# A change to a kernel

A Trainium2 kernel in Tile for eight cores. Each change is traced through the code before it is run; then its result is given, and at the end why.

## The inputs

From the reference program:

~~~python
D_MODEL = 1024
BATCH = 1
SEQ = 256
DEPTH = 2
GRID_W = 64
CTX_LEN = 256
N_MOD = 9
RET_HEADS = 4
RET_DK = 256
RET_DV = 512
RET_CHUNK = 128
ATT_HEADS = 8
ATT_KV_HEADS = 2
ATT_HD = 128
Q_BLOCK = 128
FFN_DIM = 2816
ROPE_THETA = 10000.0
EPS = 1e-6
N_RET = (DEPTH + 1) // 2
N_ATT = DEPTH // 2
ADA_SCALE = 0.5
kernel_name = "hybrid_retention_gqa_macaron_dit"
F32 = jnp.float32
_drawn_inputs = setup_float32
def setup_float32(seed: int = 0) -> dict:
    key = jax.random.key(0)
    ks = jax.random.split(key, 20)
    D = D_MODEL
    nrm = lambda k, shp, fan: jax.random.normal(k, shp, F32) * fan ** -0.5
    ret_in = RET_HEADS * (2 * RET_DK + 2 * RET_DV)
    att_in = (ATT_HEADS + 2 * ATT_KV_HEADS) * ATT_HD
    base = jnp.log(-jnp.log1p(-(2.0 ** (-5.0 - jnp.arange(RET_HEADS, dtype=F32)))))
    return {
        "x": jax.random.normal(ks[0], (BATCH, SEQ, D), F32),
        "c": jax.random.normal(ks[1], (BATCH, D), F32),
        "ctx": jax.random.normal(ks[2], (BATCH, CTX_LEN, D), F32),
        "c_ctx": jax.random.normal(ks[3], (D,), F32),
        "ada_w": nrm(ks[4], (DEPTH, D, N_MOD * D), D) * ADA_SCALE,
        "ada_b": 0.01 * jax.random.normal(ks[5], (DEPTH, N_MOD * D), F32),
        "norm_g": 1.0 + 0.02 * jax.random.normal(ks[6], (DEPTH, 3, D), F32),
        "ffn_w1": nrm(ks[7], (DEPTH, 2, D, 2 * FFN_DIM), D),
        "ffn_w2": nrm(ks[8], (DEPTH, 2, FFN_DIM, D), FFN_DIM),
        "ret_w_in": nrm(ks[9], (N_RET, D, ret_in), D),
        "ret_w_out": nrm(ks[10], (N_RET, RET_HEADS * RET_DV, D), RET_HEADS * RET_DV),
        "ret_decay_f": base[None] + 0.01 * jax.random.normal(ks[11], (N_RET, RET_HEADS), F32),
        "ret_decay_b": base[None] + 0.01 * jax.random.normal(ks[12], (N_RET, RET_HEADS), F32),
        "att_w_qkv": nrm(ks[13], (N_ATT, D, att_in), D),
        "att_w_o": nrm(ks[14], (N_ATT, ATT_HEADS * ATT_HD, D), ATT_HEADS * ATT_HD),
        "att_q_gain": 1.0 + 0.02 * jax.random.normal(ks[15], (N_ATT, ATT_HD), F32),
        "att_k_gain": 1.0 + 0.02 * jax.random.normal(ks[16], (N_ATT, ATT_HD), F32),
        "final_g": 1.0 + 0.02 * jax.random.normal(ks[17], (D,), F32),
    }
def setup_float32(seed=0):
    import zlib
    import numpy as np
    out = dict(_drawn_inputs(seed))
    spreads = {}
    factors = {'ada_b': 4.237, 'norm_g': 5.705, 'att_q_gain': 8.0, 'att_k_gain': 8.0, 'final_g': 2.869}
    for name, (base, spread) in spreads.items():
        noise = np.random.default_rng([zlib.crc32(name.encode()), seed]).standard_normal(out[name].shape)
        drawn = base * np.exp(spread * noise) if base else spread * noise
        out[name] = __import__('jax').numpy.asarray(drawn.astype(out[name].dtype))
    for name, factor in factors.items():
        out[name] = (out[name] * factor).astype(out[name].dtype)
    return out
def setup_inputs():
    return {k: jnp.asarray(v).astype(jnp.bfloat16) for k, v in setup_float32(0).items()}
~~~

## The kernel

This version passes the check below. Parts that the changes do not touch are left out, as marked.

~~~python
import numpy as np
import concourse.bass as bass
from concourse import mybir
BF = mybir.dt.bfloat16
F16 = mybir.dt.float16
F32 = mybir.dt.float32
ALU = mybir.AluOpType
AF = mybir.ActivationFunctionType
ALL = ("core_a", "core_b", "hbm")
T = 256
EPS = 1e-6
HSC = 2.0 ** -5
OSC = 2.0 ** -8
def input_shard_spec():
    return {
        "x": (None, None, ALL),
        "ctx": (None, None, ALL),
        "c": (None, ALL),
        "c_ctx": (ALL,),
        "ada_w": (None, ALL, None),
        "norm_g": (None, None, ALL),
        "final_g": (ALL,),
# ... lines 23 to 45 left out
class Order:
    def __init__(self):
        self.now, self.gens, self.flags = 0.0, [], {}
    def spawn(self, gen, prio, ready=None, flag=None):
        self.gens.append([self.now if ready is None else ready, prio, gen, flag, False])
    def set_prio(self, prio):
        self.cur[1] = prio
    def up(self, name):
        return name in self.flags and self.flags[name] <= self.now
    def raise_flag(self, name, after=0.0):
        self.flags[name] = self.now + after
    def run(self):
        while self.gens:
            best = None
            for g in self.gens:
                t = g[0]
                if g[3] is not None:
                    if g[3] not in self.flags:
                        continue
                    t = max(t, self.flags[g[3]])
                key = (max(t, self.now), g[1] - 100 * g[4])
                if best is None or key < best[0]:
                    best = (key, g)
            assert best is not None, [(g[1], g[3]) for g in self.gens]
            (t, _), g = best
            self.now = t
            self.cur = g
            try:
                r = next(g[2])
            except StopIteration:
                self.gens.remove(g)
                continue
            self.now += r[0]
            g[0] = self.now + r[1]
            g[3] = r[2] if len(r) > 2 else None
            g[4] = len(r) > 3
def kernel(tc, ins, outs):
    nc = tc.nc
    with tc.manual_schedule():
        _kernel(tc, nc, ins, outs[0])
def _kernel(tc, nc, ins, out):
    V, S, G, PE, SP = nc.vector, nc.scalar, nc.gpsimd, nc.tensor, nc.sync
# ... lines 88 to 97 left out
    GRP = [list(range(8))]
    MM = 0.125
    with tc.sbuf_pool(name="w", bufs=1) as wp, tc.sbuf_pool(name="st", bufs=1) as st, \
            tc.sbuf_pool(name="tmp", bufs=2) as tp, \
            tc.psum_pool(name="ps", bufs=6) as pp, tc.psum_pool(name="pt", bufs=2) as pq:
        def psum(w=512, dt=F32):
            return pp.tile([128, w], dt, name="ps", tag="ps")
        def psmall(w, dt=F32):
            return pq.tile([128, w], dt, name="pt", tag="pt")
        NR = 29
        rows = st.tile([64, 128], BF, name="rows")
        V.memset(rows[0:2, :], 0.0)
        xin = [st.tile([128, 2, 128], BF, name=f"xin{s}") for s in range(2)]
        ids = st.tile([128, 256], F16, name="ids")
        dec = st.tile([128, 2], BF, name="dec")
        pm = st.tile([128, 8], F32, name="pm")
        ident, rotm = ids[:, 0:128], ids[:, 128:256]
        ada = [wp.tile([128, 9 * 1024], BF, name=f"ada{l}") for l in range(2)]
        w1 = [[None, None], [None, None]]
        w2 = [[None, None], [None, None]]
        for l, f in ((0, 0), (0, 1), (1, 0)):
            w1[l][f] = wp.tile([128, 8, 704], BF, name=f"w1_{l}{f}")
            w2[l][f] = wp.tile([128, 3, 1024], BF, name=f"w2_{l}{f}")
        wri = wp.tile([128, 8, 1024], BF, name="wri")
        wro = wp.tile([128, 2, 1024], BF, name="wro")
        cs = st.tile([128, 2, 256], F16, name="cs")
        ccol = st.tile([128, 2], BF, name="ccol")
        dtab = st.tile([128, 3, 512], BF, name="dtab")
        zero1 = st.tile([128, 1], F32, name="zero1")
        V.memset(zero1[:], 0.0)
        dum = st.tile([128, 1], F32, name="dum")
# ... lines 129 to 141 left out
        S.dma_start(out=dec[:, 1:2], in_=ins["ret_decay_b"][:, :].to_broadcast([128, 1]))
        S.dma_start(out=dtab[:, 2, :], in_=d_dm[:, :])
        SP.dma_start(out=rows[26:27, :], in_=ins["final_g"][:].unsqueeze(0))
        SP.dma_start(out=rows[27:28, :], in_=ins["att_q_gain"][:, :])
        SP.dma_start(out=rows[28:29, :], in_=ins["att_k_gain"][:, :])
        pend = []
        def load(dst, src, depth=2, after=None):
            i = SP.dma_start(out=dst, in_=src)
            if after is not None or len(pend) >= depth:
                tc.add_manual_dep(i.ins, after.ins.name if after is not None else pend[-depth], mybir.DependencyInfo(
                    mybir.DependencyClass.Sync, mybir.DependencyReason.DATA), reason="pace the weight loads")
            pend.append(i.ins.name)
        def load_w1(l, f, gs=(0, 1), khs=(0, 1), after=None):
            v = ins["ffn_w1"][l, f, :, :].rearrange("(k p) (g n) -> p k g n", p=128, g=2)
            for g in gs:
                for kh in khs:
                    load(w1[l][f][:, 4 * kh:4 * kh + 4, 352 * g:352 * g + 352],
                         v[:, 4 * kh:4 * kh + 4, g, bass.ds(pid * 352, 352)],
                         after=after)
        def load_w2(l, f, after=None):
            v = ins["ffn_w2"][l, f, :, :]
            load(w2[l][f][:, 0:2, :], v[0:256, :].rearrange("(k p) n -> p k n", p=128), after=after)
            load(w2[l][f][0:96, 2, :], v[256:352, :])
        def load_ret():
            v = ins["ret_w_in"][0, :, :].rearrange("(k p) n -> p k n", p=128)
            hd = pid // 2
            load(wri[:, :, 256:512], v[:, :, bass.ds(hd * 256 + 1024, 256)])
            load(wri[:, :, 0:256], v[:, :, bass.ds(hd * 256, 256)])
            load(wri[:, :, 512:768], v[:, :, bass.ds(pid * 256 + 2048, 256)])
            load(wri[:, :, 768:1024], v[:, :, bass.ds(pid * 256 + 4096, 256)])
            load(cs[:], d_ret[:, :, :])
        load_w1(0, 0, gs=(0,), khs=(0,))
        def load_ada(l, j0, j1):
            for j in range(j0, j1):
                load(ada[l][:, 1024 * j:1024 * j + 1024], ins["ada_w"][l, :, 1024 * j:1024 * j + 1024])
        def early_loads(after):
            load_w2(0, 0, after=after)
            load_ada(0, 3, 9)
            load_ret()
            load(pm[:], d_pid[bass.ds(pid, 1), :, :].rearrange("o p f -> (o p) f"))
            load(wro[:], ins["ret_w_out"][0, :, :].rearrange("(k p) n -> p k n", p=128))
            load_w1(0, 1)
            load_w2(0, 1)
            load_ada(1, 0, 9)
            load_w1(1, 0)
            load_w2(1, 0)
        lt = wp.tile([128, 8192], BF, name="wri2", tag="wri")
        wqk = lt[:, 0:3072].rearrange("p (k n) -> p k n", k=8)
        wao = lt[:, 3072:4096]
        csa = st.tile([128, 2, 256], F32, name="csa", tag="csa")
        lt = wp.tile([128, 9 * 1024], BF, name="late", tag="ada0")
        w1[1][1] = lt[:, 0:5632].rearrange("p (k n) -> p k n", k=8)
        w2[1][1] = lt[:, 5632:8704].rearrange("p (k n) -> p k n", k=3)
        def late_loads():
            v = ins["att_w_qkv"][0, :, :].rearrange("(k p) n -> p k n", p=128)
            kv = pid // 4
            load(wqk[:, :, 128:256], v[:, :, bass.ds(kv * 128 + 1024, 128)])
            load(wqk[:, :, 256:384], v[:, :, bass.ds(kv * 128 + 1280, 128)])
            load(wqk[:, :, 0:128], v[:, :, bass.ds(pid * 128, 128)])
            load(wao, ins["att_w_o"][0, :, :])
            load(csa[:], d_att[:, :, :])
            load_w1(1, 1)
            load_w2(1, 1)
        H = [st.tile([128, 8, T + 1], F16, name=f"H{s}") for s in range(2)]
        R = [st.tile([128, 8, T], F16, name=f"R{s}") for s in range(2)]
        FO = R[1]
        NSUM = 14
        SU = [st.tile([128, 8, 2], F32, name=f"SU{i}") for i in range(NSUM)]
        MJ = [(0, 0, 3), (0, 3, 9), (1, 0, 9)]
        RM = [st.tile([128, 8, 2 * (j1 - j0)], F32, name=f"RM{i}") for i, (l, j0, j1) in enumerate(MJ)]
        nsum = [0]
        od = Order()
        ones_b = st.tile([128, 1], BF, name="ones_b")
        V.memset(ones_b[:], 1.0)
        cols = st.tile([128, NR], F32, name="cols")
        identb = st.tile([128, 128], BF, name="identb")
        sc4 = st.tile([128, 4], BF, name="sc4")
        scf = st.tile([128, 2], F32, name="scf")
# ... lines 220 to 223 left out
        X = [st.tile([128, T], F32, name=f"X{s}") for s in range(2)]
        mod = st.tile([128, 18, 2], F32, name="mod")
        gsc = st.tile([128, 6, 2], F32, name="gsc")
        gat = st.tile([128, 6, 2], F32, name="gat")
        gw = st.tile([128, 6], F32, name="gw")
        V.memset(gw[:], 0.5)
        V.memset(gw[:, 1:5:3], 1.0)
        with tc.collective(replica_groups=GRP, shared_outs=[t[:] for t in H + R + SU + RM], sems=44) as cc:
            sems = list(cc.sems)
            def gather(dst, src):
                sem = sems.pop(0)
                inc = cc.remote_dma_broadcast_einops(dst, src, remote_sem=sem, repeat="R p f -> S p R f")
                cc.wait_inc(sem, inc, acquire=[dst])
            def alltoall(dst, src):
                sem = sems.pop(0)
                inc = cc.remote_dma_broadcast_einops(dst, src, remote_sem=sem, rearrange="R p S f -> S p R f")
                cc.wait_inc(sem, inc, acquire=[dst])
            def modulation(i):
                l, j0, j1 = MJ[i]
                n = j1 - j0
                p = psmall(32 * n)
                for j in range(j0, j1):
                    for r in range(8):
                        o = (j - j0) * 8 + r
                        PE.matmul(p[:, 4 * o:4 * o + 4], lhsT=ada[l][:, 1024 * j + 128 * r:1024 * j + 128 * r + 128],
                                  rhs=sc4[:], start=True, stop=True)
                    if i:
                        yield (0.5, 0.0)
                lo = tp.tile([128, 8 * n, 2], F32, name="mlo", tag="mlo", bufs=1)
                src = tp.tile([128, 8, 2 * n], F32, name="msrc", tag=f"msrc{i}", bufs=1)
                pv = p[:].rearrange("p (o q) -> p o q", q=4)
                V.tensor_copy(lo[:], pv[:, :, 2:4])
                w = V.tensor_tensor(src[:].rearrange("p r (j s) -> p r j s", s=2),
                                pv[:, :, 0:2].rearrange("p (j r) s -> p r j s", r=8),
                                lo[:].rearrange("p (j r) s -> p r j s", r=8), op=ALU.add)
                alltoall(RM[i][:], src[:])
                if i == 0:
                    load_w1(0, 0, gs=(0,), khs=(1,), after=w)
                    load_w1(0, 0, gs=(1,))
                yield (0.0, 2.0)
                mj = mod[:, 9 * l + j0:9 * l + j1, :]
                V.tensor_reduce(mj, RM[i][:].rearrange("p r (j s) -> p j s r", s=2), axis=mybir.AxisListType.X, op=ALU.add)
                V.tensor_tensor(mj, mj, cols[:, 2 + 9 * l + j0:2 + 9 * l + j1].unsqueeze(2).to_broadcast([128, n, 2]),
                                op=ALU.add)
                sets = {0: ((0, 1),), 1: ((1, 3),), 2: ((3, 6),)}[i]
                for k, e in sets:
                    V.scalar_tensor_tensor(gsc[:, k:e, :], mod[:, 3 * k + 1:3 * e:3, :], 1.0,
                                           cols[:, 20 + k:20 + e].unsqueeze(2).to_broadcast([128, e - k, 2]),
                                           op0=ALU.add, op1=ALU.mult)
                    V.tensor_tensor(gat[:, k:e, :], mod[:, 3 * k + 2:3 * e:3, :],
                                    gw[:, k:e].unsqueeze(2).to_broadcast([128, e - k, 2]), op=ALU.mult)
                od.raise_flag(f"mod{i}")
            nhalf = st.tile([128, 2], F32, name="nhalf")
            V.memset(nhalf[:], -0.5)
            epst = {}
            def eps_tile(v):
                if v not in epst:
                    epst[v] = st.tile([128, 1], F32, name=f"eps{len(epst)}")
                    V.memset(epst[v][:], v)
                return epst[v][:]
            for e in (EPS * HSC * HSC / 8, EPS * OSC * OSC / 2, EPS):
                eps_tile(e)
            def rsqrt(v, name, dt=F16):
                r = st.tile([128, 2], dt, name=name)
                G.tensor_tensor(r[:], v, nhalf[:], op=ALU.pow)
                return r
            def bcast_tok(r, n, name):
                pb = psmall(128 * n)
                for b in range(n):
                    PE.matmul(pb[:, 128 * b:128 * b + 128], lhsT=r[:, b:b + 1].to_broadcast([128, 128]),
                              rhs=ident, start=True, stop=True)
                rb = tp.tile([128, 128 * n], F32, name=name, tag="rb%d" % n, bufs=4)
                S.activation(rb[:], pb[:], AF.Copy)
                return rb
            def send_sums(sq_list, scale, eps):
# ... lines 299 to 305 left out
                own = st.tile([128, 2], F32, name=f"own{i}")
# ... lines 307 to 312 left out
            def token_total(i, masked=False):
                tot = st.tile([128, 2], F32, name=f"tot{i}")
                src = SU[i][:].rearrange("p r b -> p b r")
                if masked:
                    sel = st.tile([128, 2, 8], F32, name=f"sel{i}")
                    V.tensor_tensor(sel[:], src, pm[:].unsqueeze(1).to_broadcast([128, 2, 8]), op=ALU.mult)
                    src = sel[:]
                V.tensor_reduce(tot[:], src, axis=mybir.AxisListType.X, op=ALU.add)
                return tot
            def norm(s, n):
                src = tp.tile([128, T + 1], F16, name="hsrc", tag="hsrc%d" % s)
                if n:
                    S.activation(src[:, 0:T], X[s][:], AF.Copy, scale=gsc[:, n, s:s + 1])
                else:
                    w = V.tensor_scalar(src[:, 0:T], X[s][:], gsc[:, n, s:s + 1], None, op0=ALU.mult)
                    if s == 0:
                        early_loads(w)
                i = 9 * (n // 3) + 3 * (n % 3)
                V.tensor_copy(src[:, T:T + 1], mod[:, i, s:s + 1])
                gather(H[s][:], src[:])
                key = f"rbc{s}{n}"
                res[key] = []
                if n:
                    sq = tp.tile([128, T], BF, name="xsq", tag="xsq")
                    S.activation(sq[:], X[s][:], AF.Square)
                    od.spawn(close(key, sq, None), -100, ready=od.now + 2.5)
                    yield (0.0, 5.0)
                else:
                    od.spawn(close(key, None, first_sums[s]), -100, ready=od.now + 2.0)
                    yield (0.0, 3.5)
                return key
            res = {}
            def close(key, sq, i):
                if sq is not None:
                    i = norm_sums(sq)
                    yield (0.1, 2.4)
                tot = token_total(i)
                r = rsqrt(tot[:], f"r{i}")
                yield (0.0, 1.1)
                res[key] += [r, bcast_tok(r, 2, "rbc")]
                od.raise_flag(key, 0.4)
            first_sums = {}
            def norm_sums(sq):
                return send_sums([sq[:]], HSC * HSC / 1024.0, EPS * HSC * HSC / 8)
            def reduce_add(s, n, pe=False):
                g = gat[:, n, s:s + 1]
                if pe:
                    p = psum(T)
                    for k in range(8):
                        PE.matmul(p[:], lhsT=ident, rhs=R[s][:, k, :], start=(k == 0), stop=(k == 7))
                    V.scalar_tensor_tensor(X[s][:], p[:], g, X[s][:], op0=ALU.mult, op1=ALU.add)
                    return
                a = tp.tile([128, 4, T], F16, name="ra", tag="ra", bufs=1)
                b = tp.tile([128, 2, T], F16, name="rb_", tag="rb_", bufs=1)
                V.tensor_tensor(a[:], R[s][:, 0:4, :], R[s][:, 4:8, :], op=ALU.add)
                V.tensor_tensor(b[:], a[:, 0:2, :], a[:, 2:4, :], op=ALU.add)
                for h in range(2):
                    V.scalar_tensor_tensor(X[s][:], b[:, h, :], g, X[s][:], op0=ALU.mult, op1=ALU.add)
            def project_out(s, lhs, rhs, scale=None):
                n = len(lhs)
                src = tp.tile([128, 8, T], F16, name="ysrc", tag="ysrc", bufs=1)
                ps = []
                for q in range(4):
                    p = psum(512)
                    ps.append(p)
                    for a in range(n - 1):
                        PE.matmul(p[:, 0:T], lhsT=lhs[a](2 * q), rhs=rhs[a], start=(a == 0), stop=False)
                    yield ((n - 1) * MM, 0.0)
                sc = None
                for q in range(4):
                    p = ps[q]
                    PE.matmul(p[:, 0:T], lhsT=lhs[n - 1](2 * q), rhs=rhs[n - 1], start=False, stop=True)
                    for a in range(n):
                        PE.matmul(p[:, T:2 * T], lhsT=lhs[a](2 * q + 1), rhs=rhs[a], start=(a == 0), stop=(a == n - 1))
                    if scale is not None and sc is None:
                        yield (0.0, 0.0, scale[0])
                        sc = scale[1][0]
                    dst = src[:, 2 * q:2 * q + 2, :]
                    pv = p[:].rearrange("p (d t) -> p d t", d=2)
                    if sc is not None:
                        V.tensor_tensor(dst, pv, sc[:].unsqueeze(1).to_broadcast([128, 2, T]), op=ALU.mult)
                    elif q == 1:
                        V.tensor_copy(dst, pv)
                    else:
                        S.activation(dst, pv, AF.Copy)
                    yield ((n + 1) * MM, 0.0)
                alltoall(R[s][:], src[:])
            def ffn(s, l, f, fin):
                a_sb = tp.tile([128, 3, T], F16, name="a_sb", tag="a_sb")
                HT = ((0, 128), (1, 128), (2, 96))
                pend_, late = [], []
                def evacuate(ht, hp, acc):
                    rbc = res[fin][1]
                    tg = tp.tile([128, T], F32, name="tg", tag="tg", bufs=3)
                    tu = tp.tile([128, T], F16, name="tu", tag="tu", bufs=3)
                    bb = tp.tile([128, 2], F32, name="bb", tag="bb", bufs=3)
                    V.tensor_tensor(tg[0:hp, :], acc[0][0:hp, 0:T], rbc[0:hp, :], op=ALU.mult)
                    S.activation(bb[0:hp, 0:1], acc[0][0:hp, T:T + 1], AF.Copy)
                    S.activation(tg[0:hp, :], tg[0:hp, :], AF.Silu, bias=bb[0:hp, 0:1])
                    V.tensor_tensor(tu[0:hp, :], acc[1][0:hp, 0:T], rbc[0:hp, :], op=ALU.mult)
                    S.activation(bb[0:hp, 1:2], acc[1][0:hp, T:T + 1], AF.Copy)
                    if late:
                        late.pop()()
                    late.append(lambda: V.scalar_tensor_tensor(a_sb[0:hp, ht, :], tu[0:hp, :], bb[0:hp, 1:2],
                                                               tg[0:hp, :], op0=ALU.add, op1=ALU.mult))
                for ht, hp in HT:
                    acc = []
                    for g in range(2):
                        p = psum(T + 1)
                        c0 = 352 * g + 128 * ht
                        for k in range(8):
                            PE.matmul(p[0:hp, :], lhsT=w1[l][f][:, k, c0:c0 + hp], rhs=H[s][:, k, :],
                                      start=(k == 0), stop=(k == 7))
                        acc.append(p)
                        yield (8 * MM, 0.0)
                    pend_.append((ht, hp, acc))
                    if ht and not od.up(fin):
                        yield (0.0, 0.0, fin)
                    while pend_ and od.up(fin):
                        evacuate(*pend_.pop(0))
                late.pop()()
                yield (0.0, 1.2)
                W = w2[l][f]
                yield from project_out(s, [lambda o, ht=ht, hp=hp: W[0:hp, ht, 128 * o:128 * o + 128] for ht, hp in HT],
                                       [a_sb[0:hp, ht, :] for ht, hp in HT])
            def values(s, W, c0, width, r, name, v):
                pb = psum(width)
                for k in range(8):
                    PE.matmul(pb[:], lhsT=H[s][:, k, T:T + 1].to_broadcast([128, 128]),
                              rhs=W[:, k, c0:c0 + width], start=(k == 0), stop=(k == 7))
                bv = tp.tile([128, width], F32, name="bv", tag="bv")
                S.activation(bv[:], pb[:], AF.Copy)
                rf = tp.tile([128, 2], F32, name="rf", tag="rf", bufs=4)
                V.tensor_copy(rf[:], r[:])
                yield (8 * MM * width / 256, 0.0)
                for b in range(2):
                    p = psum(width)
                    for k in range(8):
                        PE.matmul(p[:], lhsT=H[s][:, k, 128 * b:128 * b + 128], rhs=W[:, k, c0:c0 + width],
                                  start=(k == 0), stop=(k == 7))
                    V.scalar_tensor_tensor(v[:, b, :], p[:], rf[:, b:b + 1], bv[:], op0=ALU.mult, op1=ALU.add)
                    yield (8 * MM * width / 256, 0.0)
            def proj_mm(s, W, c0):
                p = psum(T + 1)
                for k in range(8):
                    PE.matmul(p[:], lhsT=W[:, k, c0:c0 + 128], rhs=H[s][:, k, :], start=(k == 0), stop=(k == 7))
                return p
            def proj_ev(p, rbc):
                u = tp.tile([128, T], F32, name="pu", tag="pu", bufs=3)
                b = tp.tile([128, 1], F32, name="pb", tag="pb", bufs=8)
                V.tensor_tensor(u[:], p[:, 0:T], rbc[:], op=ALU.mult)
                S.activation(b[:], p[:, T:T + 1], AF.Copy)
                return u, b
            mxx = st.tile([128, 2, 256], F32, name="mxx")
            mxc = st.tile([128, 2, 256], F32, name="mxc")
            def masks():
                lnk = float(np.log(OSC / 16.0))
                lg = st.tile([128, 2], F32, name="lg")
                bias = st.tile([128, 3], F32, name="mbias")
                nlb = st.tile([128, 1], F32, name="nlb")
                V.memset(bias[:, 2:3], lnk)
                e = [tp.tile([128, 512], F32, name=f"e{i}", tag=("ra", "sg")[i], bufs=1) for i in range(2)]
                S.activation(lg[:], dec[:], AF.Exp)
                V.tensor_scalar(lg[:], lg[:], -1.0, None, op0=ALU.mult)
                V.tensor_scalar(bias[:, 0:2], lg[:], 256.0, lnk, op0=ALU.mult, op1=ALU.add)
                V.tensor_scalar(nlb[:], lg[:, 1:2], -1.0, None, op0=ALU.mult)
                fx, fc = mxx[:].rearrange("p i t -> p (i t)"), mxc[:].rearrange("p i t -> p (i t)")
                S.activation(fc, dtab[:, 2, :], AF.Exp, scale=lg[:, 0:1], bias=bias[:, 0:1])
                S.activation(e[1][:], dtab[:, 2, :], AF.Exp, scale=nlb[:], bias=bias[:, 1:2])
                d0, d1, d2 = dtab[:, 0, :], dtab[:, 1, :], dtab[:, 2, :]
                V.tensor_scalar(d0, d2, 0.0, 1e30, op0=ALU.is_lt, op1=ALU.mult)
                V.tensor_scalar(d1, d2, 0.0, 1e30, op0=ALU.is_gt, op1=ALU.mult)
                V.tensor_tensor(d0, d0, d2, op=ALU.max)
                V.scalar_tensor_tensor(d1, d2, -1.0, d1, op0=ALU.mult, op1=ALU.max)
                S.activation(fx, d0, AF.Exp, scale=lg[:, 0:1], bias=bias[:, 2:3])
                S.activation(e[0][:], d1, AF.Exp, scale=lg[:, 1:2], bias=bias[:, 2:3])
                S.activation(dum[:], zero1[:], AF.Silu)
                def add():
                    V.tensor_tensor(fx, fx, e[0][:], op=ALU.add)
                    V.tensor_tensor(fc, fc, e[1][:], op=ALU.add)
                return add
            ret_k, ret_v = {}, {}
            def retention(s, fin):
                qk, rbc = [], None
                for nm, c0 in (("k", 256), ("q", 0)):
                    ps = []
                    for i in range(2):
                        ps.append(proj_mm(s, wri, c0 + 128 * i))
                        yield (8 * MM, 0.0)
                    if rbc is None:
                        yield (0.0, 0.0, fin)
                        r, rbc = res[fin]
                    d = tp.tile([128, 2, T], F16, name=f"ret_{nm}{s}", tag=f"ret_{nm}{s}", bufs=1)
                    for i in range(2):
                        u, b = proj_ev(ps[i], rbc)
                        S.activation(d[:, i, :], u[:], AF.Identity, bias=b[:])
                    if s == 0:
                        w = tp.tile([128, 2, T], F16, name=f"rot_{nm}", tag=f"rot_{nm}", bufs=1)
                        m = [tp.tile([128, 2, T], F16, name=f"rm{i}", tag=f"rm{i}", bufs=1) for i in range(2)]
                        cos, sin = cs[:, 0, :], cs[:, 1, :]
                        V.tensor_tensor(m[0][:], d[:], cos.unsqueeze(1).to_broadcast([128, 2, T]), op=ALU.mult)
                        V.tensor_tensor(m[1][:], d[:], sin.unsqueeze(1).to_broadcast([128, 2, T]), op=ALU.mult)
                        V.tensor_tensor(w[:, 0, :], m[0][:, 0, :], m[1][:, 1, :], op=ALU.subtract)
                        V.tensor_tensor(w[:, 1, :], m[0][:, 1, :], m[1][:, 0, :], op=ALU.add)
                        d = w
                    qk.append(d)
                ret_k[s], q = qk
                ret_v[s] = tp.tile([128, 2, 256], F16, name=f"ret_v{s}", tag=f"ret_v{s}", bufs=1)
                yield from values(s, wri, 512, 256, r, f"ret_v{s}", ret_v[s])
                od.raise_flag(f"retkv{s}", 0.5)
                sg = tp.tile([128, 2, T], F32, name="sg", tag="sg", bufs=1)
                for i in range(2):
                    p = proj_mm(s, wri, 768 + 128 * i)
                    u, b = proj_ev(p, rbc)
                    S.activation(sg[:, i, :], u[:], AF.Silu, bias=b[:])
                    yield (8 * MM, 0.0)
                blocks = [(1, i, mxc if s == 0 else mxx) for i in range(2)]
                if s == 0:
                    blocks = [(0, i, mxx) for i in range(2)] + blocks
                P = []
                for (ks, i, M) in blocks:
                    p = psum(T)
                    for d in range(2):
                        PE.matmul(p[:], lhsT=ret_k[ks][:, d, 128 * i:128 * i + 128], rhs=q[:, d, :],
                                  start=(d == 0), stop=(d == 1))
                    t = tp.tile([128, T], F16, name="rP", tag="rP", bufs=4)
                    V.tensor_tensor(t[:], p[:], M[:, i, :], op=ALU.mult)
                    P.append(t)
                yield (2 * len(blocks) * MM, 0.6, None, True)
                go = tp.tile([128, 2, T], F16, name="go", tag="go", bufs=1)
                sqs = []
                for d in range(2):
                    p = psum(T)
                    for a, (ks, i, M) in enumerate(blocks):
                        PE.matmul(p[:], lhsT=ret_v[ks][:, i, 128 * d:128 * d + 128], rhs=P[a][:],
                                  start=(a == 0), stop=(a == len(blocks) - 1))
                    sq = tp.tile([128, T], BF, name="osq", tag="osq")
                    S.activation(sq[:], p[:], AF.Square)
                    sqs.append(sq[:])
                    V.tensor_tensor(go[:, d, :], p[:], sg[:, d, :], op=ALU.mult)
                yield (2 * len(blocks) * MM, 0.9, None, True)
                i = send_sums(sqs, 1.0 / 512.0, EPS * OSC * OSC / 2)
                sc_ = {}
                def close_o():
                    tot = token_total(i, masked=True)
                    ro = rsqrt(tot[:], f"r{i}")
                    yield (0.0, 1.1)
                    sc_[0] = bcast_tok(ro, 2, "rob")
                    od.raise_flag(f"rob{s}", 0.3)
                od.spawn(close_o(), -100, ready=od.now + 2.4)
                yield (0.2, 1.8)
                yield from project_out(s, [lambda o, k=k: wro[:, k, 128 * o:128 * o + 128] for k in range(2)],
                                       [go[:, k, :] for k in range(2)], scale=(f"rob{s}", sc_))
            gains = {"q": cols[:, 27:28], "k": cols[:, 28:29]}
            kall = st.tile([128, 512], F16, name="kall")
            att_v = [st.tile([128, 2, 128], F16, name=f"att_v{s}") for s in range(2)]
            def headnorm(p, rbc, gain, dst, rope, name):
                u, b = proj_ev(p, rbc)
                sq = tp.tile([128, T], BF, name="hsq", tag="hsq")
                S.activation(sq[:], u[:], AF.Square, bias=b[:])
                gb = tp.tile([128, 1], F32, name="gb", tag="gb", bufs=3)
                V.tensor_tensor(gb[:], b[:], gain, op=ALU.mult)
                w = tp.tile([128, T], F32, name="hw", tag="hw", bufs=2)
                S.activation(w[:], u[:], AF.Identity, scale=gain, bias=gb[:])
                yield (0.0, 1.2)
                p = psmall(2)
                for a in range(2):
                    PE.matmul(p[:, a:a + 1], lhsT=sq[:, 128 * a:128 * a + 128], rhs=ones_b[:], start=True, stop=True)
                tot = st.tile([128, 2], F32, name=name + "_t")
                S.activation(tot[:], p[:], AF.Identity, scale=1.0 / 128.0, bias=eps_tile(EPS))
                r = rsqrt(tot[:], name)
                yield (0.1, 1.0)
                rb = bcast_tok(r, 2, "hrb")
                if not rope:
                    V.tensor_tensor(dst, w[:], rb[:], op=ALU.mult)
                    yield (0.1, 0.7)
                else:
                    wn = tp.tile([128, T], F16, name="wn", tag="wn")
# ... lines 591 to 594 left out
                    m0 = tp.tile([128, T], F32, name="am0", tag="am0", bufs=1)
                    m1 = tp.tile([128, T], F32, name="am1", tag="am1", bufs=1)
# ... lines 597 to 600 left out
                od.raise_flag(name)
            def att_ctx(fin):
                p = proj_mm(1, wqk, 128)
                yield (8 * MM, 0.0)
                yield (0.0, 0.0, fin)
                r, rbc = res[fin]
                od.spawn(headnorm(p, rbc, gains["k"], kall[:, 256:512], False, "ak1"), -100)
                yield from values(1, wqk, 256, 128, r, "att_v1", att_v[1])
                od.raise_flag("av1", 0.5)
            def attention(fin):
                q = tp.tile([128, T], F16, name="att_q", bufs=1)
# ... lines 612 to 625 left out
                ISQ = 128.0 ** -0.5
                pT = tp.tile([128, 4, T], F16, name="pT", bufs=1)
                pes = []
                for b in range(2):
                    p = psum(512)
                    PE.matmul(p[:], lhsT=q[:, 128 * b:128 * b + 128], rhs=kall[:], start=True, stop=True)
                    mx = tp.tile([128, 1], F32, name="mx")
                    V.tensor_reduce(mx[:], p[:], axis=mybir.AxisListType.X, op=ALU.max)
                    V.tensor_scalar(mx[:], mx[:], -ISQ, None, op0=ALU.mult)
                    pe_ = tp.tile([128, 512], F16, name="pe_")
                    rs = tp.tile([128, 1], F32, name="rs")
                    S.activation(pe_[:], p[:], AF.Exp, bias=mx[:], scale=ISQ, accum_out=rs[:])
                    pes.append((pe_, rs))
                for b in range(2):
                    pe_, rs = pes[b]
                    V.reciprocal(rs[:], rs[:])
                    V.tensor_scalar(pe_[:], pe_[:], rs[:], None, op0=ALU.mult)
                    pt = psum(512, F16)
                    for a in range(4):
                        PE.transpose(pt[:, 128 * a:128 * a + 128], pe_[:, 128 * a:128 * a + 128], ident)
                    V.tensor_copy(pT[:, :, 128 * b:128 * b + 128], pt[:].rearrange("p (a t) -> p a t", a=4))
                S.activation(dum[:], zero1[:], AF.Silu)
                po = psum(T)
                for a in range(4):
                    PE.matmul(po[:], lhsT=att_v[a // 2][:, a % 2, :], rhs=pT[:, a, :], start=(a == 0), stop=(a == 3))
                o = tp.tile([128, T], F16, name="att_o", bufs=1)
                S.activation(o[:], po[:], AF.Copy)
                src = tp.tile([128, 8, T], F16, name="ysrc", tag="ysrc", bufs=1)
                for q4 in range(4):
                    p = psum(512)
                    for d in range(2):
                        o_ = 2 * q4 + d
                        PE.matmul(p[:, T * d:T * d + T], lhsT=wao[:, 128 * o_:128 * o_ + 128], rhs=o[:],
                                  start=True, stop=True)
                    dst, pv = src[:, 2 * q4:2 * q4 + 2, :], p[:].rearrange("p (d t) -> p d t", d=2)
                    if q4 % 2:
                        V.tensor_copy(dst, pv)
                    else:
                        S.activation(dst, pv, AF.Copy)
                alltoall(R[0][:], src[:])
            A2A = 3.2
            def stream(s):
                p = 1 - s
                fin = yield from norm(s, 0)
                yield from ffn(s, 0, 0, fin)
                yield (0.0, A2A, "mod1", True)
                od.set_prio(2 + p)
                reduce_add(s, 0)
                fin = yield from norm(s, 1)
                if s == 0:
                    yield (0.0, 0.0, "retkv1")
                yield from retention(s, fin)
                if s == 0:
                    late_loads()
                yield (0.0, A2A, None, True)
                od.set_prio(4 + p)
                reduce_add(s, 1)
                fin = yield from norm(s, 2)
                yield from ffn(s, 0, 1, fin)
                yield (0.0, A2A, "mod2", True)
                od.set_prio(6 + p)
                reduce_add(s, 2)
                fin = yield from norm(s, 3)
                yield from ffn(s, 1, 0, fin)
                yield (0.0, A2A, None, True)
                od.set_prio(8 + p)
                reduce_add(s, 3)
                fin = yield from norm(s, 4)
                if s == 1:
                    yield from att_ctx(fin)
                    return
                yield from attention(fin)
                yield (0.0, A2A, None, True)
                reduce_add(0, 4, pe=True)
                fin = yield from norm(0, 5)
                yield from ffn(0, 1, 1, fin)
                yield (0.0, A2A, None, True)
                reduce_add(0, 5, pe=True)
                sq = tp.tile([128, T], BF, name="xsq", tag="xsq")
                S.activation(sq[:], X[0][:], AF.Square)
                xf = tp.tile([128, T], F16, name="xf", bufs=1)
                fgs = st.tile([128, 1], F32, name="fgs")
                V.tensor_scalar(fgs[:], cols[:, 26:27], HSC, None, op0=ALU.mult)
                S.activation(xf[:], X[0][:], AF.Copy, scale=fgs[:])
                pf = psum(T, F16)
                for b in range(2):
                    PE.transpose(pf[:, 128 * b:128 * b + 128], xf[:, 128 * b:128 * b + 128], ident)
                fsrc = tp.tile([128, T], F16, name="fsrc", bufs=1)
                V.tensor_copy(fsrc[:], pf[:])
                gather(FO[:], fsrc[:])
                i = norm_sums(sq)
                tot = token_total(i)
                rf = rsqrt(tot[:], f"r{i}", F32)
                for b in range(2):
                    ob = tp.tile([128, 8, 128], BF, name="ob")
                    src = FO[:].rearrange("p r (b f) -> p b r f", b=2)[:, b]
                    if b:
                        V.tensor_scalar(ob[:], src, rf[:, b:b + 1], None, op0=ALU.mult)
                    else:
                        S.activation(ob[:], src, AF.Copy, scale=rf[:, b:b + 1])
                    (SP if b else S).dma_start(out=out[0, 128 * b:128 * b + 128, :],
                                               in_=ob[:].rearrange("p r f -> p (r f)"))
            m0 = modulation(0)
            next(m0)
            add_masks = masks()
            for s in (1, 0):
                px = psmall(256, BF)
                for b in range(2):
                    PE.transpose(px[:, 128 * b:128 * b + 128], xin[s][:, b, :], identb[:])
                V.tensor_copy(X[s][:], px[:])
                sq = tp.tile([128, T], BF, name="xsq", tag="xsq")
                V.tensor_tensor(sq[:], X[s][:], X[s][:], op=ALU.mult)
                first_sums[s] = sq
            pr = psmall(64, BF)
            PE.transpose(pr[:, 0:NR], rows[0:NR, :], identb[0:NR, 0:NR])
            V.tensor_copy(cols[:], pr[:, 0:NR])
            V.tensor_scalar(cols[:, 20:26], cols[:, 20:26], HSC, None, op0=ALU.mult)
            for s in (1, 0):
                first_sums[s] = norm_sums(first_sums[s])
            warm = psum(512)
            for i in range(14):
                PE.matmul(warm[:], lhsT=identb[:], rhs=ada[0][:, 0:512], start=True, stop=True)
            for _ in m0:
                pass
            od.now = 9.0
            od.spawn(stream(1), 0)
            od.spawn(stream(0), 1)
            def late_masks():
                add_masks()
                yield (0.0, 0.0)
            od.spawn(late_masks(), 4, ready=11.0)
            od.spawn(modulation(1), -1, ready=19.0)
            od.spawn(modulation(2), -1, ready=58.0)
            od.run()
~~~

## The check

Each version is built for the chip and then run in the instruction-level simulator with its race detector on. The run must end, and the outputs must be finite and agree with the reference within bounds. A version can fail by a data race, a semaphore race, a deadlock, NaN or inf, wrong values, a read of memory that it has not written, or a refusal by the build. The simulator fills memory that was never written with NaN and refuses most reads of bytes that still belong to an earlier tile. Tile gives a tile its slot at its first write; tiles of one tag take their slots in the order in which the code first writes them, while other ready work may be reordered; a deadlock over slots is found when the kernel is built.

## Change 1, to the kernel above

~~~diff
--- before.py
+++ after.py
@@ -145,7 +145,7 @@
         SP.dma_start(out=rows[27:28, :], in_=ins["att_q_gain"][:, :])
         SP.dma_start(out=rows[28:29, :], in_=ins["att_k_gain"][:, :])
         pend = []
-        def load(dst, src, depth=2, after=None):
+        def load(dst, src, depth=3, after=None):
             i = SP.dma_start(out=dst, in_=src)
             if after is not None or len(pend) >= depth:
                 tc.add_manual_dep(i.ins, after.ins.name if after is not None else pend[-depth], mybir.DependencyInfo(
@@ -471,7 +471,12 @@
                 bias = st.tile([128, 3], F32, name="mbias")
                 nlb = st.tile([128, 1], F32, name="nlb")
                 V.memset(bias[:, 2:3], lnk)
-                e = [tp.tile([128, 512], F32, name=f"e{i}", tag=("ra", "sg")[i], bufs=1) for i in range(2)]
+                e = [tp.tile([128, 512], F32, name=f"e{i}", tag=("ra", "pT")[i], bufs=1) for i in range(2)]
+                d0, d1, d2 = dtab[:, 0, :], dtab[:, 1, :], dtab[:, 2, :]
+                V.tensor_scalar(d0, d2, 0.0, 1e30, op0=ALU.is_lt, op1=ALU.mult)
+                V.tensor_scalar(d1, d2, 0.0, 1e30, op0=ALU.is_gt, op1=ALU.mult)
+                V.tensor_tensor(d0, d0, d2, op=ALU.max)
+                V.scalar_tensor_tensor(d1, d2, -1.0, d1, op0=ALU.mult, op1=ALU.max)
                 S.activation(lg[:], dec[:], AF.Exp)
                 V.tensor_scalar(lg[:], lg[:], -1.0, None, op0=ALU.mult)
                 V.tensor_scalar(bias[:, 0:2], lg[:], 256.0, lnk, op0=ALU.mult, op1=ALU.add)
@@ -479,11 +484,6 @@
                 fx, fc = mxx[:].rearrange("p i t -> p (i t)"), mxc[:].rearrange("p i t -> p (i t)")
                 S.activation(fc, dtab[:, 2, :], AF.Exp, scale=lg[:, 0:1], bias=bias[:, 0:1])
                 S.activation(e[1][:], dtab[:, 2, :], AF.Exp, scale=nlb[:], bias=bias[:, 1:2])
-                d0, d1, d2 = dtab[:, 0, :], dtab[:, 1, :], dtab[:, 2, :]
-                V.tensor_scalar(d0, d2, 0.0, 1e30, op0=ALU.is_lt, op1=ALU.mult)
-                V.tensor_scalar(d1, d2, 0.0, 1e30, op0=ALU.is_gt, op1=ALU.mult)
-                V.tensor_tensor(d0, d0, d2, op=ALU.max)
-                V.scalar_tensor_tensor(d1, d2, -1.0, d1, op0=ALU.mult, op1=ALU.max)
                 S.activation(fx, d0, AF.Exp, scale=lg[:, 0:1], bias=bias[:, 2:3])
                 S.activation(e[0][:], d1, AF.Exp, scale=lg[:, 1:2], bias=bias[:, 2:3])
                 S.activation(dum[:], zero1[:], AF.Silu)
@@ -493,7 +493,7 @@
                 return add
             ret_k, ret_v = {}, {}
             def retention(s, fin):
-                qk, rbc = [], None
+                rbc = None
                 for nm, c0 in (("k", 256), ("q", 0)):
                     ps = []
                     for i in range(2):
@@ -515,12 +515,16 @@
                         V.tensor_tensor(w[:, 0, :], m[0][:, 0, :], m[1][:, 1, :], op=ALU.subtract)
                         V.tensor_tensor(w[:, 1, :], m[0][:, 1, :], m[1][:, 0, :], op=ALU.add)
                         d = w
-                    qk.append(d)
-                ret_k[s], q = qk
-                ret_v[s] = tp.tile([128, 2, 256], F16, name=f"ret_v{s}", tag=f"ret_v{s}", bufs=1)
-                yield from values(s, wri, 512, 256, r, f"ret_v{s}", ret_v[s])
-                od.raise_flag(f"retkv{s}", 0.5)
-                sg = tp.tile([128, 2, T], F32, name="sg", tag="sg", bufs=1)
+                    if nm == "q":
+                        q = d
+                        break
+                    ret_k[s] = d
+                    ret_v[s] = tp.tile([128, 2, 256], F16, name=f"ret_v{s}", tag=f"ret_v{s}", bufs=1)
+                    yield from values(s, wri, 512, 256, r, f"ret_v{s}", ret_v[s])
+                    od.raise_flag(f"retkv{s}", 0.5)
+                    if s == 1:
+                        od.set_prio(3.5)
+                sg = tp.tile([128, 2, T], F16, name="sg", tag="sg", bufs=2)
                 for i in range(2):
                     p = proj_mm(s, wri, 768 + 128 * i)
                     u, b = proj_ev(p, rbc)
@@ -535,18 +539,18 @@
                     for d in range(2):
                         PE.matmul(p[:], lhsT=ret_k[ks][:, d, 128 * i:128 * i + 128], rhs=q[:, d, :],
                                   start=(d == 0), stop=(d == 1))
-                    t = tp.tile([128, T], F16, name="rP", tag="rP", bufs=4)
+                    t = tp.tile([128, T], F16, name="rP", tag="rP", bufs=6)
                     V.tensor_tensor(t[:], p[:], M[:, i, :], op=ALU.mult)
                     P.append(t)
                 yield (2 * len(blocks) * MM, 0.6, None, True)
-                go = tp.tile([128, 2, T], F16, name="go", tag="go", bufs=1)
+                go = tp.tile([128, 2, T], F16, name="go", tag="go", bufs=2)
                 sqs = []
                 for d in range(2):
                     p = psum(T)
                     for a, (ks, i, M) in enumerate(blocks):
                         PE.matmul(p[:], lhsT=ret_v[ks][:, i, 128 * d:128 * d + 128], rhs=P[a][:],
                                   start=(a == 0), stop=(a == len(blocks) - 1))
-                    sq = tp.tile([128, T], BF, name="osq", tag="osq")
+                    sq = tp.tile([128, T], BF, name="osq", tag="osq", bufs=4)
                     S.activation(sq[:], p[:], AF.Square)
                     sqs.append(sq[:])
                     V.tensor_tensor(go[:, d, :], p[:], sg[:, d, :], op=ALU.mult)
@@ -665,30 +669,30 @@
                 alltoall(R[0][:], src[:])
             A2A = 3.2
             def stream(s):
-                p = 1 - s
+                first = 1 - s
                 fin = yield from norm(s, 0)
                 yield from ffn(s, 0, 0, fin)
                 yield (0.0, A2A, "mod1", True)
-                od.set_prio(2 + p)
+                od.set_prio(2 + first)
                 reduce_add(s, 0)
                 fin = yield from norm(s, 1)
                 if s == 0:
                     yield (0.0, 0.0, "retkv1")
                 yield from retention(s, fin)
-                if s == 0:
+                if s == 1:
                     late_loads()
                 yield (0.0, A2A, None, True)
-                od.set_prio(4 + p)
+                od.set_prio(4 + s)
                 reduce_add(s, 1)
                 fin = yield from norm(s, 2)
                 yield from ffn(s, 0, 1, fin)
                 yield (0.0, A2A, "mod2", True)
-                od.set_prio(6 + p)
+                od.set_prio(6 + s)
                 reduce_add(s, 2)
                 fin = yield from norm(s, 3)
                 yield from ffn(s, 1, 0, fin)
                 yield (0.0, A2A, None, True)
-                od.set_prio(8 + p)
+                od.set_prio(8 - s)
                 reduce_add(s, 3)
                 fin = yield from norm(s, 4)
                 if s == 1:
@@ -727,7 +731,6 @@
                                                in_=ob[:].rearrange("p r f -> p (r f)"))
             m0 = modulation(0)
             next(m0)
-            add_masks = masks()
             for s in (1, 0):
                 px = psmall(256, BF)
                 for b in range(2):
@@ -742,8 +745,9 @@
             V.tensor_scalar(cols[:, 20:26], cols[:, 20:26], HSC, None, op0=ALU.mult)
             for s in (1, 0):
                 first_sums[s] = norm_sums(first_sums[s])
+            add_masks = masks()
             warm = psum(512)
-            for i in range(14):
+            for i in range(7):
                 PE.matmul(warm[:], lhsT=identb[:], rhs=ada[0][:, 0:512], start=True, stop=True)
             for _ in m0:
                 pass
@@ -754,6 +758,6 @@
                 add_masks()
                 yield (0.0, 0.0)
             od.spawn(late_masks(), 4, ready=11.0)
-            od.spawn(modulation(1), -1, ready=19.0)
+            od.spawn(modulation(1), -1, ready=23.0)
             od.spawn(modulation(2), -1, ready=58.0)
             od.run()
~~~

### Trace

1. Hunks in diff order.
 - `load` default depth 2 to 3: pacing deps on the SP DMAs.
 - `masks`: e[1] moves from tag "sg" to tag "pT"; the four V ops making d0/d1 move ahead of the S work.
 - `retention`: k, then `values`, flag `retkv{s}`, prio 3.5 for s=1, then q. sg becomes F16 with bufs 2, rP 4 to 6, go 1 to 2, osq 2 to 4.
 - `stream`: `late_loads()` moves from s=0 to s=1 (tags wri, ada0, csa); prios become 4+s, 6+s, 8-s.
 - `masks()` is called after the first `norm_sums`; warm matmuls 14 to 7; modulation(1) ready 19 to 23.

2. Pacing. `pend[-depth]` with `len(pend) >= depth` indexes at least three entries, so the name exists. Each dep points to an earlier instruction, so no backward edge arises. The consumers' waits on the loaded tiles are independent of pacing. Closed.

3. Masks. d0 = dtab[:,0], d1 = dtab[:,1]; both read only d2 = dtab[:,2], which no line overwrites. fc and e[1] read dtab[:,2] too, so the move changes no value. e[1] is 512*4 = 2048 bytes; pT is 4*256*2 = 2048 bytes, both bufs=1. pT is first written in attention, while `add_masks` reads e[1] in `late_masks`, ready at 11. e[0] shares "ra" with `reduce_add`, which a stream reaches only after flag mod1. Does anything read mxx or fc before masks runs? No: outside `masks` only retention reads them, and later. Closed.

4. Retention names. In the "k" trip `r` is set at the fin yield, then `ret_k[s] = d` (w for s=0), and both come before `values` uses `r`. In the "q" trip `q = d; break`. The later `for d in range(2)` rebinding does not touch q or ret_k. rm0/rm1 have one slot each, reused by q after k's reads are traced. sg as F16 enters `V.tensor_tensor(go, p, sg)`: one PSUM input, one SBUF input, legal; go was already F16, so half precision on Silu values stays in the same error class, and gate values of tens are far from the fp16 maximum.

5. The riskiest item: `late_loads` writes wri2 in wri's slot once stream 1 leaves retention. Does stream 0 still issue matmuls on wri after that? The Order loop is deterministic, so run it by hand.
 - 9.0: both norms, ready 12.5; closes at 11.0 and 12.1, flags 12.5; late_masks at 11.
 - 12.5 to 18.5: stream 1, six accumulators; ready 19.7. Stream 0 takes two, to 20.5. Stream 1 project_out to 23.0, then modulation(1) (prio -1) 23.0 to 26.0, ready 28.0; stream 1's last q ends 26.5, ready 29.7.
 - Stream 0 runs accumulators 3 to 6 to 30.5; mod1 is raised at 28.5. Stream 1 at 30.5: prio 2, norm(1,1), ready 35.5. Stream 0 project_out ends about 34.8, ready 38.0.
 - Stream 1 k: 35.5 to 37.5; rbc11 flag about 38.0. Stream 0 at 38.0: prio 3, norm(0,1), ready 43.0. Stream 1 values 38 to 41; retkv1 up by 41.6; prio 3.5; q to 43.1.
 - Stream 0 k: 43.1 to 45.1, then waits for fin. Stream 1 gate projections 45.1 to 47.1. Stream 0 values, q, gate: 47.1 to 54.1. That is stream 0's last use of wri.
 - P and output: stream 0 at 54.1 and 55.7, stream 1 at 55.1 and 56.7. modulation(2) runs from 58.0 to 62.7 around the closes. Stream 0 project_out 62.7 to about 64.7; stream 1's 64.7 to 66.7.
 So `late_loads` is traced near 66.7, 12 units after stream 0's last wri matmul. The tile release covers all wri accessors.

6. "late" shares ada0. ada[0]'s readers are modulation(0), warm, and modulation(1) ending at 26.0; 66.7 is later. w1[1][1] and w2[1][1] are used only by stream 0 after attention; wqk only after norm 4. All are written before they are read.

7. PSUM slots: tag "ps" has 6. Question: can two streams hold more, with PE stuck ahead of the broadcast that frees them? Stream 0's two accumulators at 18.5 to 20.5 plus stream 1's four project_out tiles make 6, and the four evacuate without a scale. At 43 to 45, stream 1's two q tiles and stream 0's two k tiles make 4. In retention, `rob0` is raised about 62.0 and `rob1` about 63.0, before either project_out resumes at q=0, so neither waits holding four tiles. At ffn(.,0,1): stream 0 reaches four pending, flag 75.3, with stream 1 done at 66.7; later stream 1's two plus stream 0's four is 6 again. No cycle. Tag "pt" has 2: modulation(2) holds one over its 9 trips while the closes use the other briefly; it closes.

8. SBUF slots with both retentions interleaved: P needs 4+2 = 6 of rP's 6; go 2 of 2; osq 4 of 4; sg 2 of 2. These are exactly the concurrent demands, so the old counts would have blocked and the new ones do not. rb2 (4): rbc11, rbc01, rob0, rob1 fit, and rbc11's last use at 47 precedes rob1. ysrc (1): stream 1's first write at 65 follows stream 0's alltoall at 64.7.

9. Collectives. Every core runs the same Order with the same numbers, so `sems.pop(0)` and SU indices agree across cores. The count of sends is unchanged, so 44 sems and NSUM 14 still fit. `wait_inc(..., acquire=[dst])` stays with each send.

10. Space. Growth is rP 1024 + go 1024 + osq 1024 = 3072 bytes; sg is 2*1024 = 2048 as before and e[1] reuses pT. Weights are 109568 bytes. The printed tmp tags come to about 65.5 KB and st to about 37.7 KB, near 212.8 KB against about 208 KiB. The small tiles' padding is a guess, and the left-out lines (220-223, send_sums, headnorm, attention) may hold tiles. The total cannot be formed exactly, so a refusal remains possible but is not shown.

11. Later order. With prios 6+s and 8-s, stream 0 reaches attention near 112 while stream 1's att_ctx starts after about 120. Would attention read kall[:,256:512] too early? `raise_flag("av1", ...)` and `od.raise_flag(name)` with "ak1" exist, and no printed line waits on them; the waiting lines lie in the left-out part of attention. Nothing printed contradicts that wait.

12. The rest. The warm tile is written and never read, so 7 trips change no value. modulation(1) at 23 only delays mod1, on which both streams yield.

13. Weighing: no fault is found on the printed lines. The riskiest new access is stream 1's `late_loads` over wri, closed by stream 0's last wri matmul at 54.1 against 66.7. The residual risk is the SBUF total, then the unseen wait in attention. The forecast is a pass.

Verdict before the run: it passes the check (chance of passing: 78 in 100).

### Result

The version deadlocked.

~~~text
concourse.bass_interp.DeadlockException: Deadlock detected!
Tile ps_1184 (needed by I-1185, InstMatmult from kernel.py::379) is waiting for a slot of tag 'ps' (without tag= or offset=, a tile's tag is its name) of pool 'ps' (bufs=6); all of that tag's slots are held by ps_1051, ps_1053, ps_1055, ps_1173, ps_1180, ps_1182.
If the tiles on a line above must be live at the same time, raise bufs= for their tag or give some of them another tag.
Core 0, ins I-1186, InstMatmult from kernel.py::384 deadlocked waiting for instruction I-1185, InstMatmult from kernel.py::379 to start in instruction I-1186
Core 0, ins I-1187, InstMatmult from kernel.py::386 deadlocked waiting for instruction I-1186, InstMatmult from kernel.py::384 to start in instruction I-1187
Core 0, ins I-1188, InstMatmult from kernel.py::386 deadlocked waiting for instruction I-1187, InstMatmult from kernel.py::386 to start in instruction I-1188
Core 0, ins I-1188, InstMatmult from kernel.py::386 deadlocked waiting for instruction I-1186, InstMatmult from kernel.py::384 to start in instruction I-1188
Core 0, ins I-1189, InstTensorTensor from kernel.py::393 deadlocked waiting for instruction I-1188, InstMatmult from kernel.py::386 to complete in instruction I-1189
Core 0, ins I-1189, InstTensorTensor from kernel.py::393 deadlocked waiting for instruction I-1186, InstMatmult from kernel.py::384 to complete in instruction I-1189
Core 0, ins I-1190, InstMatmult from kernel.py::384 deadlocked waiting for instruction I-1188, InstMatmult from kernel.py::386 to start in instruction I-1190
Core 0, ins I-1192, InstMatmult from kernel.py::386 deadlocked waiting for instruction I-1191, InstMatmult from kernel.py::386 to start in instruction I-1192
Core 0, ins I-1192, InstMatmult from kernel.py::386 deadlocked waiting for instruction I-1190, InstMatmult from 
~~~

## Trying a fix

The unscaled-to-scaled sequence at lines 379, 384, 386 and 393 is retention's `project_out`. `ps_1184` is its fourth tile; `ps_1173`, `ps_1180` and `ps_1182` are its first three. `ps_1051`, `ps_1053` and `ps_1055`, two numbers apart, fit the last three tiles of stream 1's call, whose first is evacuated. Recounted, prio 3.5 lets stream 1 begin near 56.3; stream 0's output and `modulation(2)` interrupt it, then stream 0 at prio 3 goes first near 62.9. It needs 3 + 4 = 7 slots of 6, and stream 1's freeing matmuls come later on PE. Step 7 missed this overlap. The message is cut after I-1192. PSUM's eight banks are taken by 6 + 2, and `ysrc` has one slot, so a repair must order the two calls; a flag does.

~~~diff
--- before.py
+++ after.py
@@ -566,4 +566,6 @@
                 od.spawn(close_o(), -100, ready=od.now + 2.4)
                 yield (0.2, 1.8)
+                if s == 0:
+                    yield (0.0, 0.0, "retout1")
                 yield from project_out(s, [lambda o, k=k: wro[:, k, 128 * o:128 * o + 128] for k in range(2)],
                                        [go[:, k, :] for k in range(2)], scale=(f"rob{s}", sc_))
@@ -681,4 +683,5 @@
                 yield from retention(s, fin)
                 if s == 1:
+                    od.raise_flag("retout1")
                     late_loads()
                 yield (0.0, A2A, None, True)
~~~

Stream 0 takes no `project_out` tile until stream 1 has traced its `alltoall`, so neither `ps` nor `ysrc` is split between the calls. Stream 1 waits on nothing from stream 0, so the flag always rises. Recounted, `late_loads` comes near 64.0, after stream 0's last `wri` matmul near 55. Later feed-forward overlaps reach 2 + 4 = 6 tiles, exactly the limit. The SBUF total and attention's left-out waits remain the main risks; a pass is likelier. Chance of passing: 75 in 100.

The patched version passed the check.

The pass confirms that ordering the two `project_out` calls removes the deadlock; the patched version was not run on a chip. It cures the fault; the price is that stream 0's call waits for the whole of stream 1's, although the change ranked stream 0 ahead at that point. "a repair must order the two calls" is too strong: fewer tiles held at once, with a second `ysrc` slot, could also serve. `ffn`, which may wait with four accumulators, remains unbounded against a `project_out`.

## Why change 1 failed

`project_out` takes four slots of a tag before it evacuates any, and under `tc.manual_schedule()` matmuls start in the written order on PE, so two calls may interleave only if every slot they hold together exists. No count guaranteed that before the change: stream 1 kept priority 2 against stream 0's 3 and, once resumed, finished first. The new `od.set_prio(3.5)` reversed those ranks, so that a plain yield let stream 0 in.

On a chip. The build stops while the instructions are being ordered, so no program exists and nothing reaches a chip.

The trace in hindsight. Step 7 went wrong: "`rob0` is raised about 62.0 and `rob1` about 63.0, before either project_out resumes". It rests on step 5's timeline, where two events fall on 38.0: the rbc11 flag (37.6 + 0.4) and stream 0's return (34.8 + 3.2). Step 5 let stream 0 go first. `Order` compares the float times before the priority and its `True` bonus, so rounding decides. The start near 56.3 that the try gives holds only with stream 1 first; that order fits the printed holders.

Even without the tie, step 7 should have asked whether a plain yield inside `project_out` lets the other stream in once the ranks are reversed: 4 + 4 exceeds `bufs=6`. Step 5's 64.7 and 66.7 fall with the timeline. So does step 8's claim on `ysrc`: stream 1 first writes that single slot when it evacuates q = 0, and still owes it q = 1 to 3 when stream 0's call wants its own. Its "exactly the concurrent demands" falls too: recounted, stream 1 has its last use of `rP` near 48.6, before stream 0 first takes a slot of that tag near 55.3.

To carry over. When a change reverses priorities between two interleaved generators, count the PSUM slots each holds across every yield, and test any near-tie of scheduler times both ways, since PE issue order fixes who can free a slot.
